# A change to a kernel

A Trainium2 kernel in Tile. Each change is traced through the code before it is run; then its result is given, and at the end why.

## The inputs

From the reference program:

~~~python
D_MODEL = 1024
BATCH = 1
SEQ = 256
DEPTH = 2
CHUNK = 64
N_A_LAYERS = DEPTH // 2
N_B_LAYERS = DEPTH - N_A_LAYERS
A_HEADS = 8
A_HEAD_K = 128
A_HEAD_V = 128
A_QK_WIDTH = A_HEADS * A_HEAD_K
A_V_WIDTH = A_HEADS * A_HEAD_V
A_CONV = 4
A_CONV_WIDTH = 2 * A_QK_WIDTH + A_V_WIDTH
A_IN_WIDTH = 2 * A_QK_WIDTH + 2 * A_V_WIDTH + 2 * A_HEADS
B_HEADS = 16
B_HEAD_DIM = 64
B_WIDTH = B_HEADS * B_HEAD_DIM
LEFT_CHUNKS = 8
BAND = (LEFT_CHUNKS + 1) * CHUNK
REL_CLIP = 256
FFN_DIM = 2816
FFN_CONV = 3
EPS = 1e-6
NEG_INF = -1e30
DEPTH_2 = 1
CTX_LEN = 256
GRID_W = 64
RET_HEADS = 4
RET_DK = 128
RET_DV = 128
RET_CHUNK = 128
RET_W = RET_HEADS * RET_DV
RET_SCALE = RET_DK ** -0.5
ATT_HEADS = 8
ATT_KV_HEADS = 2
ATT_GROUP = ATT_HEADS // ATT_KV_HEADS
ATT_HD = 64
ATT_W = ATT_HEADS * ATT_HD
ATT_SCALE = ATT_HD ** -0.5
Q_BLOCK = 128
MIX_W = RET_W + ATT_W
D_FF = 4 * D_MODEL
ROPE_BASE = 10000.0
RQ_OFF = 0
RK_OFF = RQ_OFF + RET_HEADS * RET_DK
RG_OFF = RV_OFF + RET_W
def setup_inputs(seed=0):
    out = dict(first_inputs(seed))
    for name, value in second_inputs(seed + 1).items():
        if name != "x":
            out[name + "_2"] = value
    return out
def setup_inputs(seed=0):
    import zlib
    import numpy as np
    out = dict(_drawn_inputs(seed))
    spreads = {}
    factors = {'a_out_norm': 4.377,
     'kv_norm': 8.0,
     'b_norm': 8.0,
     'b_rel_bias': 4.945,
     'f_norm': 2.922,
     'f_conv_b': 5.925,
     'final_norm': 2.784,
     'norm1_g_2': 8.0,
     'norm2_g_2': 8.0,
     'ret_gn_g_2': 8.0,
     'q_norm_g_2': 8.0,
     'k_norm_g_2': 8.0,
     'final_norm_g_2': 2.738}
    for name, (base, spread) in spreads.items():
        noise = np.random.default_rng([zlib.crc32(name.encode()), seed]).standard_normal(out[name].shape)
        drawn = base * np.exp(spread * noise) if base else spread * noise
        out[name] = jnp.asarray(drawn.astype(out[name].dtype))
    for name, factor in factors.items():
        out[name] = (out[name] * factor).astype(out[name].dtype)
    return out
~~~

## The kernel

This version passes the check below. Parts that the changes do not touch are left out, as marked.

~~~python
from contextlib import ExitStack, contextmanager
import numpy as np
import concourse.bass as bass
import concourse.tile as tile
from concourse import bacc, mybir
from concourse._compat import with_exitstack
from concourse.bass_utils import run_bass_kernel_spmd
F32 = mybir.dt.float32
F32R = mybir.dt.float32r
AF = mybir.ActivationFunctionType
ALU = mybir.AluOpType
AX = mybir.AxisListType
PSUM = bass.MemoryType.PSUM
S = 256
D = 1024
KD = 8
FF = 2816
KF = 22
FF2 = 4096
EPS = 1e-6
NVW = 1
XGN = (4, 3, 4)
# ... lines 23 to 29 stand in the diff
         "norm1", "norm2", "final2"]
COLS = {}
_off = 0
for _n, _w in [("gains", 72), ("a_conv", 96), ("a_on", 1), ("A_log", 8), ("ba_bias", 1), ("ba_sgn", 1),
               ("f_conv0", 132), ("f_conv1", 132), ("f_b0", 44), ("f_b1", 44), ("b_mod", 48),
               ("gn", 4), ("qg", 64), ("kg", 64), ("rate", 8)]:
    COLS[_n] = (_off, _w)
    _off += _w
NPAR = _off
NPAR0 = COLS["f_conv0"][0]
CMAT = ["tri", "suf", "maskM", "maskA", "lo16"]
def const_mats():
    r = np.arange(128)
    i, j = r[:, None], r[None, :]
    m = {}
    m["tri"] = (i <= j).astype(np.float32)
    m["suf"] = (i > j).astype(np.float32)
    m["maskM"] = (i > j).astype(np.float32)
    m["maskA"] = (j >= i).astype(np.float32)
    m["lo16"] = ((j // 16 % 2 == 0) & (i // 16 == j // 16 + 1)).astype(np.float32)
    return np.ascontiguousarray(np.concatenate([m[n] for n in CMAT], axis=1))
def rope_consts():
# ... lines 52 to 58 left out
    aa = np.concatenate([row[:, None] * af, col[:, None] * af], axis=-1)
# ... lines 60 to 63 left out
    tab = np.concatenate(out, axis=-1)
# ... lines 65 to 75 left out
def prep(x, a_norm, a_w_in, a_conv, a_A_log, a_dt_bias, a_out_norm, a_w_out, kv_norm, w_kv, b_norm,
# ... lines 77 to 96 left out
    d["par"] = np.ascontiguousarray(np.concatenate(parts, axis=1))
    d["cm"] = const_mats()
    d["ident"] = np.eye(128, dtype=np.float32)
# ... lines 100 to 104 left out
    d["w_a"] = units(np.concatenate([w[:, 1024:2048], w[:, 0:1024], w[:, 2048:4096]], axis=1), 256)
# ... lines 106 to 112 left out
    d["w_k"] = units(w_kv[:, :1024], 256)
    d["w_v"] = units(w_kv[:, 1024:], 256)
    d["w_q"] = units(b_w_q[0], 256)
    d["w_bo"] = units(b_w_out[0], 256)
    rb = np.full((128, 16, 384), -1e30, np.float32)
# ... lines 118 to 122 left out
    rb[:64, :, 0:64] = b0[:64, :, 0:64]
    rb[64:, :, 0:128] = b0[64:]
    rb[:64, :, 128:320] = b1[:64, :, 0:192]
    rb[64:, :, 128:384] = b1[64:]
    d["rb"] = rb
# ... lines 128 to 141 left out
def tile_kernel(ctx: ExitStack, tc: tile.TileContext, I: dict, out: bass.AP):
    nc = tc.nc
    V, A, T, G = nc.vector, nc.scalar, nc.tensor, nc.gpsimd
    tables = {AF.Silu: "silu_and_others", AF.Exp: "natural_log_exp_and_others",
              AF.Ln: "natural_log_exp_and_others"}
    state = {"set": None, "last": None}
# ... lines 148 to 150 left out
    def act(out, in_, func, **kw):
        def chain(i):
            if state["last"] is not None:
                tc.add_manual_dep(i.ins, state["last"].name, mybir.DependencyInfo(
                    mybir.DependencyClass.NoSync, mybir.DependencyReason.DATA), reason="table sets")
            state["last"] = i.ins
        name = tables.get(func)
        if name and name != state["set"]:
            chain(A.preload_act_table_set(name))
            state["set"] = name
        i = A.activation(out, in_, func, **kw)
        if name:
            chain(i)
        return i
    cst = ctx.enter_context(tc.tile_pool(name="cst", bufs=1))
    rawp = ctx.enter_context(tc.tile_pool(name="rawp", bufs=3))
    hip = ctx.enter_context(tc.tile_pool(name="hip", bufs=3))
    lop = ctx.enter_context(tc.tile_pool(name="lop", bufs=3))
    hp = ctx.enter_context(tc.tile_pool(name="hp", bufs=1))
    tp = ctx.enter_context(tc.tile_pool(name="tp", bufs=2))
    cur = {}
    pspool = ctx.enter_context(tc.tile_pool(name="ps", bufs=1, space=PSUM))
    used = {b: b for b in range(8)}
    def bank(role):
        b = min(cur["banks"][role], key=used.get)
        used[b] = max(used.values()) + 1
        return f"b{b}"
    def roles(**num):
        free = sorted(used, key=used.get)
        cur["banks"], cur["roles"] = {}, {}
        for role, (n, names) in num.items():
            cur["banks"][role], free = free[:n], free[n:]
            cur["roles"].update({name: role for name in names})
    def axp(shape, name="ax"):
        return pspool.tile(shape, F32, name=name, tag=bank(cur["roles"][name]))
    def mmp(name="mm"):
        return axp([128, 2, S], name)
# ... lines 188 to 191 left out
    def pc(name, i=0, n=1):
        o = COLS[name][0] + i
        return par0[:, o:o + n] if o < NPAR0 else par[:, o - NPAR0:o - NPAR0 + n]
# ... lines 195 to 201 left out
    modp = ctx.enter_context(tc.tile_pool(name="modp", bufs=1))
    mod = modp.tile([128, 48], F32, name="mod", tag="mod")
    modc = modp.tile([128, 16], F32, name="modc", tag="modc")
    ident = modp.tile([128, 128], F32, name="ident", tag="ident")
    def bc_mid(ap, n):
        return ap.unsqueeze(1).to_broadcast([ap.shape[0], n, ap.shape[1]])
    def wload(src, kt, c, parts=1, before=None, dve=False, site=None):
        pool = min(POOLS.get(site, 0), kt)
        raw = rawp.tile([128, kt, c], F32, name="raw", tag="raw")
        hi = hip.tile([128, kt, c], F32R, name="whi", tag="whi")
        lo = lop.tile([128, kt, c], F32R, name="wlo", tag="wlo")
        for i in range(parts):
            ks = slice(i * kt // parts, (i + 1) * kt // parts)
            if before:
                before(i)
            nc.sync.dma_start(out=raw[:, ks], in_=src.rearrange("p (k c) -> p k c", k=kt)[:, ks])
            (V.tensor_copy if dve else A.copy)(hi[:, ks], raw[:, ks])
            cut = (i + 1) * kt // parts - (pool // parts)
            for E, a, b in ((V, i * kt // parts, cut), (G, cut, (i + 1) * kt // parts)):
                if a < b:
                    E.tensor_tensor(out=lo[:, a:b], in0=raw[:, a:b], in1=hi[:, a:b], op=ALU.subtract)
        return hi, lo
    def mm3(ps, lh, ll, rh, rl, first, last):
        T.matmul(ps, lh, rh, start=first, stop=False)
        T.matmul(ps, lh, rl, start=False, stop=False)
        T.matmul(ps, ll, rh, start=False, stop=last)
    def proj_T(w, x, kt=KD, c=256):
        (wh, wl), (xh, xl) = w, x
        ps = mmp()
        for j in range(c // 128):
            for k in range(kt):
                cs = slice(j * 128, j * 128 + 128)
# ... lines 234 to 239 stand in the diff
        for k in range(KD):
            for j in range(2):
                cs = slice(j * 128, j * 128 + 128)
                mm3(pj[j], wh[:, k, cs], wl[:, k, cs], xh[:, k, :], xl[:, k, :], k == 0, k == KD - 1)
        return pj
    def proj_N(w, x):
        (wh, wl), (xh, xl) = w, x
        ps = mmp()
        for t in range(2):
            ts = slice(t * 128, t * 128 + 128)
            for k in range(KD):
                T.matmul(ps[:, t, :], xh[:, k, ts], wh[:, k, :], start=k == 0, stop=False)
                T.matmul(ps[:, t, :], xh[:, k, ts], wl[:, k, :], start=False, stop=False)
                T.matmul(ps[:, t, :], xl[:, k, ts], wh[:, k, :], start=False, stop=k == KD - 1)
        return ps
    def sumsq_add(acc, src, first, scale=None):
        n = src.shape[1]
        dst = acc if first else tp.tile([128, 2, S], F32, name="sq", tag="sq")[:, 0:n]
        if scale is None:
            act(dst, src, AF.Square)
        else:
            for j in range(n):
                act(dst[:, j, :], src[:, j, :], AF.Square, scale=scale[:, j:j + 1])
        if not first:
            V.tensor_tensor(out=acc, in0=acc, in1=dst, op=ALU.add)
    def rstd_of(ps, n, shape, tag="rstd", bufs=1, pool=None, late=False):
        y = tp.tile(shape, F32, name="ry", tag="ry" + tag, bufs=bufs)
        act(y, ps, AF.Ln, bias=epst, scale=1.0 / n)
        act(y, y, AF.Exp, scale=-0.5)
        t = (pool or tp).tile(shape, F32, name="rt", tag="rt" + tag, bufs=bufs)
        if late:
            V.tensor_scalar(out=t, in0=ps, scalar1=-0.5 / n, scalar2=-0.5 * EPS, op0=ALU.mult, op1=ALU.add)
            V.tensor_tensor(out=t, in0=t, in1=y, op=ALU.mult)
            V.tensor_tensor(out=t, in0=t, in1=y, op=ALU.mult)
            V.scalar_tensor_tensor(out=t, in0=t, scalar=1.5, in1=y, op0=ALU.add, op1=ALU.mult)
            return t
        act(t, y, AF.Square)
        V.scalar_tensor_tensor(out=t, in0=ps, scalar=n * EPS, in1=t, op0=ALU.add, op1=ALU.mult)
        V.tensor_scalar(out=t, in0=t, scalar1=-0.5 / n, scalar2=1.5, op0=ALU.mult, op1=ALU.add)
        V.tensor_tensor(out=t, in0=t, in1=y, op=ALU.mult)
        return t
    def fold(acc):
        V.tensor_tensor(out=acc[:, 0, :], in0=acc[:, 0, :], in1=acc[:, 1, :], op=ALU.add)
    def sumsq_last(acc, src, j, scale=None):
        sumsq_add(acc[:, 0:1, :], src, False, scale)
        if not j:
            fold(acc)
    def ones_sum(acc, name="ax"):
        ps = axp([128, S], name)
# ... lines 289 to 292 left out
    def sumsq(src):
        acc = tp.tile([128, 2, S], F32, name="acc", tag="acc", bufs=1)
# ... lines 295 to 298 left out
    xgp = ctx.enter_context(tc.tile_pool(name="xgp", bufs=1))
# ... lines 300 to 302 left out
    def split_gain(xg, src, gcol, ks):
        for k in ks:
            g = gcol[:, k:k + 1]
            act(xg[0][:, k, :], src[:, k, :], AF.Identity, scale=g)
            V.scalar_tensor_tensor(out=xg[1][:, k, :], in0=src[:, k, :], scalar=g,
                                   in1=xg[0][:, k, :], op0=ALU.mult, op1=ALU.subtract)
    def times_rstd(ps, rstd):
        u = tp.tile([128, 2, S], F32, name="un", tag="xn")
        if isinstance(ps, list):
            for j in range(2):
                V.tensor_tensor(out=u[:, j, :], in0=ps[j], in1=rstd, op=ALU.mult)
        else:
            V.tensor_tensor(out=u, in0=ps, in1=bc_mid(rstd, 2), op=ALU.mult)
        return u
    def split_mod(dst, src, rstd, gm, sh):
        xh, xl = dst
        for k in range(KD):
            xn = tp.tile([128, S], F32, name="xm", tag="xn")
            V.scalar_tensor_tensor(out=xn, in0=src[:, k, :], scalar=gm[:, k:k + 1], in1=rstd,
                                   op0=ALU.mult, op1=ALU.mult)
            act(xh[:, k, :], xn, AF.Identity, bias=sh[:, k:k + 1])
            V.scalar_tensor_tensor(out=xl[:, k, :], in0=xn, scalar=sh[:, k:k + 1], in1=xh[:, k, :],
                                   op0=ALU.add, op1=ALU.subtract)
        return xh, xl
    def split_norm(pool, src, rstd, gname, sfx=""):
        xh = pool.tile([128, KD, S], F32R, name="xh", tag="xh" + sfx, bufs=1)
        xl = pool.tile([128, KD, S], F32R, name="xl", tag="xl" + sfx, bufs=1)
        for p in range(4):
            xn = tp.tile([128, 2, S], F32, name="xn", tag="xn")
            for j in range(2):
                k = 2 * p + j
                V.scalar_tensor_tensor(out=xn[:, j, :], in0=src[:, k, :], scalar=gain(gname, k),
                                       in1=rstd, op0=ALU.mult, op1=ALU.mult)
            A.copy(xh[:, 2 * p:2 * p + 2, :], xn)
            (G if p < POOLS.get("X" + gname, 0) else V).tensor_tensor(out=xl[:, 2 * p:2 * p + 2, :], in0=xn, in1=xh[:, 2 * p:2 * p + 2, :],
                            op=ALU.subtract)
        return xh, xl
    def residual(h, u, ps, gate, js=(0, 1)):
# ... lines 341 to 349 left out
    def take(h, u, pj, gate, nxt, xg, acc, js=(0, 1)):
# ... lines 351 to 357 left out
    def out_start(wname, x):
        w = wload(I[wname][0], KD, 256, site=f"{wname}0")
        pj = [mmp(), mmp()]
        seen = []
        def feed(*ks):
            for k in ks:
                seen.append(k)
                for j in range(2):
                    cs = slice(j * 128, j * 128 + 128)
                    mm3(pj[j][:, j, :], w[0][:, k, cs], w[1][:, k, cs], x[0][:, k, :], x[1][:, k, :],
                        len(seen) == 1, len(seen) == KD)
            return pj
        return feed
    def out_residual(wname, x, h, gate=None, nxt=None, xg=None, first=None):
        xg = xg or xg_tiles()
        acc = tp.tile([128, 2, S], F32, name="acc", tag="acc", bufs=1)
        xh, xl = x
        if first:
            take(h, 0, first, gate, nxt, xg, acc)
        for u in range(1 if first else 0, 4):
            pj = [mmp()] * 2 if u < 3 else [mmp(), mmp()]
            wh, wl = wload(I[wname][u], KD, 256, site=f"{wname}{u}")
            for j in range(2):
                for k in range(KD):
                    cs = slice(j * 128, j * 128 + 128)
# ... lines 383 to 389 left out
    def delta(h):
# ... lines 391 to 394 left out
        with tc.tile_pool(name="dr", bufs=1, space=bass.MemoryType.DRAM) as dr, \
                tc.tile_pool(name="ph0", bufs=1) as ph, tc.tile_pool(name="ph0b", bufs=2) as pb:
            xg = xg_tiles()
# ... lines 398 to 413 left out
            rstd = rstd_fin(sumsq(h))
# ... lines 415 to 427 left out
            sm = [128, 2, 16]
# ... lines 429 to 492 left out
            kT = ph.tile([128, 8, S], F32, name="kT", tag="kT")
            qT = ph.tile([128, 8, S], F32, name="qT", tag="qT")
# ... lines 495 to 500 left out
            Pa = ph.tile(sys_, F32, name="P", tag="P")
            G.memset(Pa, 0.0)
            Xa = ph.tile([64, 16, 64], F32, name="X", tag="X")
# ... lines 504 to 507 left out
            Mt, at = {}, {}
# ... lines 509 to 511 left out
            def decays(hg, c):
                rp = axp(kv4, "rp")
                cs = slice(c * 128, c * 128 + 128)
                for hh in range(4):
                    T.matmul(rp[:, hh, :], gsel[:, hg * 4 + hh, cs], rows16[1][:, cs], start=True, stop=True)
                a = ph.tile(kv4, F32, name="at", tag=f"at{c}{hg}")
# ... lines 518 to 529 left out
            def query(u):
                ps = proj_T(wload(I["w_a"][4 + u], KD, 256, dve=True, site=f"a{4 + u}"), cur["x"])
                act(qT[:, 2 * u:2 * u + 2, :], conv4(ps, 2 * u), AF.Silu)
            def key(u):
                w = (w0, w1)[u] if u < 2 else wload(I["w_a"][u], KD, 256, site=f"a{u}")
                un = times_rstd(proj_T(w, xg), rstd)
                act(kT[:, 2 * u:2 * u + 2, :], conv4(un, 8 + 2 * u), AF.Silu)
# ... lines 537 to 581 left out
                tri_ = ph.tile([128, 16, 16], F32, name="T", tag="bar")
# ... lines 583 to 600 left out
            def inside(hg):
                for c in range(2):
                    kq = axp(kv4, "kq")
                    for hh in range(4):
                        cs = slice(c * 128, c * 128 + 128)
# ... lines 606 to 628 left out
            def upper16():
                pp = axp(blk, "pp")
# ... lines 631 to 647 left out
            def upper32():
                pp = axp(blk, "pp")
# ... lines 650 to 661 left out
            def upper64(c):
                pp = axp([64, 8, 64], "pp")
# ... lines 664 to 666 left out
            def value(u):
                ps = proj_T(vw.get(u) or wload(I["w_a"][8 + u], KD, 256, site=f"a{8 + u}"), cur["x"])
                y = conv4(ps, 16 + 2 * u)
                vs = y
                act(vs, y, AF.Silu)
                vp = axp([128, 2, 2, 128], "vp")
                for j in range(2):
                    for c in range(2):
                        T.transpose(vp[:, c, j, :], vs[:, j, c * 128:c * 128 + 128], ident)
                for j in range(2):
                    for c in range(2):
                        hd = 2 * u + j
                        act(bv[:, c, hd, :], vp[:, c, j, :], AF.Identity, scale=br[:, c, hd:hd + 1])
# ... lines 680 to 708 left out
            def normed(hg, c):
# ... lines 710 to 712 left out
                V.tensor_tensor(out=sq, in0=sq, in1=grp(qT, c, hg), op=ALU.add)
                ss = axp(kv4, "sp" if c else "op")
                T.matmul(ss, ones, sq, start=True, stop=True)
                r = tp.tile(kv4, F32, name="orr", tag="xn")
                act(r, ss, AF.Ln, bias=epsq, scale=1.0 / 128)
                act(r, r, AF.Exp, scale=-0.5)
                V.tensor_tensor(out=o, in0=o, in1=r, op=ALU.mult)
            yh = ph.tile([128, KD, S], F32R, name="yh", tag="P")
            yl = ph.tile([128, KD, S], F32R, name="yl", tag="bv")
            feeds = []
            def outputs(hg):
                for c in range(2):
                    r = at[c, hg]
                    V.scalar_tensor_tensor(out=r, in0=r, scalar=pc("a_on"), in1=grp(zs, c, hg),
                                           op0=ALU.mult, op1=ALU.mult)
                    A.copy(grp(yh, c, hg), r)
                    V.tensor_tensor(out=grp(yl, c, hg), in0=r, in1=grp(yh, c, hg), op=ALU.subtract)
                if not feeds:
                    feeds.append(out_start("w_ao", (yh, yl)))
                return feeds[0](*range(4 * hg, 4 * hg + 4))
            gp = {}
            steps.update(G=lambda u: gp.update({u: gate(u)}), S=lambda u: gated(u, gp[u]), N=normed,
                         O=lambda g: gp.update(first=outputs(g)))
            for step in LORDER.split():
                if step in steps:
                    steps[step]()
                else:
                    steps[step[0]](*[int(c) for c in step[1:]])
            return out_residual("w_ao", (yh, yl), h, nxt=gain("f_norm0", 0, 8), first=gp["first"])
    def conv_ffn(h, acc, xg, l, nxt, also, also_up, done=None):
        roles(mm=(7, ("mm",)), a=(1, ("ax",)))
        with tc.tile_pool(name=f"pf{l}", bufs=1) as ph, tc.tile_pool(name=f"pf{l}b", bufs=2) as pb:
            ps = proj_first(wload(I[f"w_up{l}"][0], KD, 256, site=f"up{l}0"), xg)
            rstd = rstd_fin(acc)
            x = split_norm(ph, h, rstd, f"f_norm{l}")
            hh_ = ph.tile([128, KF, S], F32R, name="hidh", tag="hidh")
            hl_ = ph.tile([128, KF, S], F32R, name="hidl", tag="hidl")
            for c in range(KF):
                if c:
                    ps = proj_T(wload(I[f"w_up{l}"][c], KD, 256, site=f"up{l}{c}"), xg if c < XGN[l] else x)
                if c < XGN[l]:
                    ps = times_rstd(ps, rstd)
                y = pb.tile([128, 2, S], F32, name="fy", tag="fy")
                for j in range(2):
                    ch = j * KF + c
                    act(y[:, j, :], ps[:, j, :], AF.Identity, scale=pc(f"f_conv{l}", 88 + ch),
                                 bias=pc(f"f_b{l}", ch))
                    for s in range(1, 3):
                        V.scalar_tensor_tensor(out=y[:, j, s:], in0=ps[:, j, :S - s],
                                               scalar=pc(f"f_conv{l}", (2 - s) * 44 + ch),
                                               in1=y[:, j, s:], op0=ALU.mult, op1=ALU.add)
                sg = pb.tile([128, S], F32, name="fsg", tag="fsg")
# ... lines 765 to 767 left out
                cur["at"] = A.copy(hh_[:, c, :], sg)
                E.tensor_tensor(out=hl_[:, c, :], in0=sg, in1=hh_[:, c, :], op=ALU.subtract)
                also_up(c)
            return down(f"w_dn{l}", 11, (hh_, hl_), h, nxt=nxt, also=also and (lambda i: also(ph, i)),
                        done=done)
    def down(wname, kt, x, h, gate=None, nxt=None, also=None, done=None):
        if not done:
            xg = xg_tiles() if nxt is not None else None
            acc = tp.tile([128, 2, S], F32, name="acc", tag="acc", bufs=1)
        xh, xl = x
        for u in range(4):
            pj = [mmp(), mmp()] if u in (0, 3) else [mmp()] * 2
            for i in range(4):
                j, b = (i // 2, i % 2) if u else (i % 2, i // 2)
                wh, wl = wload(I[wname][2 * (2 * u + j) + b], kt, 128, site=f"{wname}{4 * u + i}")
                if also:
                    also(4 * u + i)
                for k in range(kt):
                    kk = b * kt + k
                    mm3(pj[j][:, j, :], wh[:, k, :], wl[:, k, :], xh[:, kk, :], xl[:, kk, :],
                        kk == 0, kk == 2 * kt - 1)
                js = () if not b or u < 3 and not j else (j,) if u == 3 else (0, 1)
                if js and done:
                    residual(h, u, pj, gate, js)
                    done(2 * u + js[0], len(js))
                elif js:
                    take(h, u, pj, gate, nxt, xg, acc, js)
        return None if done else (h, acc, xg)
    def chunk_attention(h, acc, xg):
        roles(mm=(3, ("mm",)), s=(2, ("sp",)), p=(2, ("pp",)), o=(1, ("op", "ax")))
        with tc.tile_pool(name="pa", bufs=1) as ph, tc.tile_pool(name="pab", bufs=2) as pb:
            ps0 = proj_first(wload(I["w_k"][0], KD, 256, site="k0"), xg)
            rstd = rstd_fin(acc)
            rcol = ph.tile([128, 2], F32, name="rcol", tag="rcol")
            rps = axp([128, 2])
            for t in range(2):
                T.matmul(rps[:, t:t + 1], rstd[0:1, 128 * t:128 * t + 128], ones[0:1, 0:1],
                         start=True, stop=True)
            V.tensor_copy(rcol, rps)
            xq = split_norm(ph, h, rstd, "b_norm", "q")
            kT = ph.tile([128, 8, S], F32, name="kT1", tag="kT1")
            qT = ph.tile([128, 8, S], F32, name="qT1", tag="qT1")
# ... lines 810 to 884 stand in the diff
            raw = pool.tile([128, D], F32, name="mraw", tag="mraw", bufs=3)
            after(nc.sync.dma_start(out=raw, in_=I["w_mod"][j]), cur["at"])
            if j < 16:
                junk = tp.tile([128, D], mybir.dt.bfloat16, name="junk", tag="sq")
                V.scalar_tensor_tensor(out=junk, in0=raw, scalar=1.0, in1=cb["cc"], op0=ALU.mult,
                                       op1=ALU.mult, accum_out=modc[:, j:j + 1])
# ... lines 891 to 899 stand in the diff
    def mod_gain(pool, gname, m, i):
        gm = pool.tile([128, 8], F32, name="gm", tag="gm" + gname + str(i))
        V.scalar_tensor_tensor(out=gm, in0=m[:, 8 * i:8 * i + 8], scalar=1.0, in1=gain(gname, 0, 8),
                               op0=ALU.add, op1=ALU.mult)
        return gm
    cx = {}
# ... lines 906 to 911 stand in the diff
        fold(acc)
        cx["x"] = split_mod(xg_tiles(), cT, rstd_fin(acc), mod_gain(ph, "norm1", modc, 1), modc)
    def context(ph):
        cx["kT"] = ph.tile([128, 4, S], F32, name="ckT", tag="ckT")
        cx["v"] = ph.tile([128, 2, 512], F32, name="cv", tag="ckv")
        cx["kall"] = ph.tile([128, 512], F32, name="kall", tag="kall")
        cx["vall"] = ph.tile([128, 4, 128], F32, name="vall", tag="vall")
    def tok_transpose(dst, src, n, name="tt"):
        ps = axp([128, n, S], name)
        for j in range(n):
            for t in range(2):
                T.transpose(ps[:, j, t * 128:t * 128 + 128], src[:, t, j * 128:j * 128 + 128], ident)
        A.copy(dst, ps)
    def head_rstd(pool, ps, n, tag):
        sq = tp.tile([128, 2, n * 64], F32, name="hsq", tag="sq")
        act(sq, ps, AF.Square)
        ss = pool.tile([128, 2, n], F32, name="hss", tag="hss" + tag)
        V.tensor_reduce(out=ss, in_=sq.rearrange("p t (n d) -> p t n d", d=64), axis=AX.X, op=ALU.add)
        return rstd_of(ss, 64, [128, 2, n], "h" + tag)
    def rope(pool, ps, cos, sin, n, d, r=None):
# ... lines 932 to 938 left out
        o = pool.tile([128, 2, n * d], F32, name="rot", tag="rot", bufs=2)
        o4 = o.rearrange("p t (n d) -> p t n d", d=d)
        V.tensor_tensor(out=o4, in0=x, in1=cos.unsqueeze(2).to_broadcast(shp), op=ALU.mult)
        b = tp.tile(shp, F32, name="rb", tag="sq")
        hs = [128, 2, n, hf]
        V.tensor_tensor(out=b[:, :, :, 0:hf], in0=x[:, :, :, hf:d],
                        in1=sin[:, :, 0:hf].unsqueeze(2).to_broadcast(hs), op=ALU.mult)
        V.tensor_tensor(out=b[:, :, :, hf:d], in0=x[:, :, :, 0:hf],
                        in1=sin[:, :, hf:d].unsqueeze(2).to_broadcast(hs), op=ALU.mult)
        V.tensor_tensor(out=o4, in0=o4, in1=b, op=ALU.add)
        return o
    def second(h, accs, mx):
        with tc.tile_pool(name="pt", bufs=1) as ph, tc.tile_pool(name="ptb", bufs=2) as pb:
            roles(mm=(2, ("mm",)), t=(1, ("tt", "ax")), s=(2, ("sp", "rs")), p=(2, ("pp", "ro", "rt")),
# ... lines 953 to 964 left out
            gm = mod_gain(ph, "norm1", mod, 1)
            V.tensor_tensor(out=gm, in0=gm, in1=gain("final_norm", 0, 8), op=ALU.mult)
            x2 = [mx.tile([128, KD, S + 2], F32R, name=n, tag=n) for n in ("x2h", "x2l")]
            x = split_mod([t[:, :, 0:S] for t in x2], h, r2, gm, mod)
# ... lines 969 to 971 left out
            for u in range(2):
                ps = proj_N(wload(I["w_in2"][2 + u], KD, 256, site=f"c{2 + u}"), cx["x"])
                k = pb.tile([128, 2, 256], F32, name="ck", tag="rot")
                A.copy(k, ps)
                tok_transpose(cx["kT"][:, 2 * u:2 * u + 2, :], k, 2)
            for u in range(2):
                ps = proj_N(wload(I["w_in2"][4 + u], KD, 256, site=f"c{4 + u}"), cx["x"])
                A.copy(cx["v"][:, :, 256 * u:256 * u + 256], ps)
            ps = proj_N(wload(I["w_in2"][10], KD, 256, site="c10"), cx["x"])
            A.copy(cx["vall"][:, 0:2, :], ps[:, :, 128:256])
            r = head_rstd(ph, ps[:, :, 0:128], 2, "k")
            kc = pb.tile([128, 2, 2, 64], F32, name="kc", tag="rot")
            V.tensor_tensor(out=kc, in0=ps[:, :, 0:128].rearrange("p t (n d) -> p t n d", d=64),
                            in1=r.unsqueeze(3).to_broadcast([128, 2, 2, 64]), op=ALU.mult)
            kg4 = pc("kg", 0, 64).unsqueeze(1).to_broadcast([128, 4, 64])
# ... lines 987 to 991 left out
            for tab, gn in ((qtab, "qg"), (ktab, "kg")):
                for o in (0, 32):
                    V.tensor_tensor(out=tab[:, 0, :, o:o + 32], in0=acos[:, :, o:o + 32],
                                    in1=bc_mid(pc(gn, o, 32), 2), op=ALU.mult)
                    V.tensor_tensor(out=tab[:, 1, :, o:o + 32], in0=asin[:, :, o:o + 32],
                                    in1=bc_mid(pc(gn, 32 - o, 32), 2), op=ALU.mult)
# ... lines 998 to 1002 left out
            act(y, pc("rate", 0, 8), AF.Exp)
            V.tensor_scalar(out=u1, in0=y, scalar1=-1.0, scalar2=1.0, op0=ALU.mult, op1=ALU.add)
            V.scalar_tensor_tensor(out=y, in0=u1, scalar=-1.0, in1=y, op0=ALU.add, op1=ALU.add)
# ... lines 1006 to 1021 left out
            oh = xgp.tile([128, KD, S], F32R, name="oh", tag="xgh")
            ol = xgp.tile([128, KD, S], F32R, name="ol", tag="xgl")
# ... lines 1024 to 1064 left out
            def retention(hd):
# ... lines 1066 to 1074 left out
                vc = slice(128 * hd, 128 * hd + 128)
# ... lines 1076 to 1100 left out
            def attention(pr, t):
                if not t:
                    ops[pr] = axp([128, S], "op")
                op = ops[pr]
                pts = []
                for e in range(2):
                    es = slice(64 * e, 64 * e + 64)
                    sp = axp([128, 512], "sp")
                    T.matmul(sp, aqT[es, pr, 128 * t:128 * t + 128], cx["kall"][es, :],
                             start=True, stop=True)
                    mx = pb.tile([128, 1], F32, name="mx2", tag="mx2", bufs=4)
                    V.tensor_reduce(out=mx, in_=sp, axis=AX.X, op=ALU.max)
                    V.tensor_scalar(out=mx, in0=mx, scalar1=-0.125, scalar2=None, op0=ALU.mult)
                    s = pb.tile([128, 512], F32, name="s2", tag="s2", bufs=3)
                    sm = pb.tile([128, 1], F32, name="sm2", tag="sm2", bufs=4)
                    act(s, sp, AF.Exp, bias=mx, scale=0.125, accum_out=sm)
                    V.reciprocal(sm, sm)
                    V.tensor_scalar(out=s, in0=s, scalar1=sm, scalar2=None, op0=ALU.mult)
                    pp = axp([128, 4, 128], "pp")
                    for j in range(4):
                        T.transpose(pp[:, j, :], s[:, 128 * j:128 * j + 128], ident)
                    pt = pb.tile([128, 4, 128], F32, name="pt2", tag=f"pt2{e}")
                    A.copy(pt, pp)
                    pts.append(pt)
                for j in range(4):
                    for e in range(2):
                        es = slice(64 * e, 64 * e + 64)
                        T.matmul(op[es, 128 * t:128 * t + 128], cx["vall"][:, j, es], pts[e][:, j, :],
                                 start=j == 0, stop=j == 3)
                if t:
                    A.copy(oh[:, 4 + pr, :], op)
                    V.tensor_tensor(out=ol[:, 4 + pr, :], in0=op, in1=oh[:, 4 + pr, :], op=ALU.subtract)
            gm2 = mod_gain(mx, "norm2", mod, 4)
            feed = None
            run = {"D": ret_decay, "G": ret_gate, "K": ret_qk, "V": ret_v, "Q": att_q, "R": retention, "A": attention}
            for step in ORDER.split():
                if step[0] == "F":
                    feed = feed or out_start("w_o2", (oh, ol))
                    first = feed(*[int(c) for c in step[1:]])
                else:
                    att_kv() if step == "KV" else run[step[0]](*[int(c) for c in step[1:]])
            x2 = [mx.tile([128, KD, S + 2], F32R, name=n, tag=n) for n in ("x2h", "x2l")]
            sh = mod[:, 24:32].unsqueeze(2).to_broadcast([128, KD, 2])
            A.copy(x2[0][:, :, S:S + 2], sh)
            V.tensor_tensor(out=x2[1][:, :, S:S + 2], in0=sh, in1=x2[0][:, :, S:S + 2], op=ALU.subtract)
            h, acc, _ = out_residual("w_o2", (oh, ol), h, mod[:, 16:24], gm2, [t[:, :, 0:S] for t in x2], first)
            return h, acc, x2, gm2
    def mlp(h, acc, xg, gm2):
        roles(mm=(7, ("mm",)), a=(1, ("ax",)))
        with tc.tile_pool(name="pm", bufs=1) as ph:
            pj = proj_first(wload(I["w_f1"][0], KD, 256, site="f10"), xg, S + 2)
            rstd = rstd_fin(acc)
            x = split_mod(xg_tiles(), h, rstd, gm2, mod[:, 24:32])
            hh_ = ph.tile([128, 32, S], F32R, name="hidh", tag="hidh")
            hl_ = ph.tile([128, 32, S], F32R, name="hidl", tag="hidl")
            for u in range(16):
                us = slice(2 * u, 2 * u + 2)
                r = tp.tile([128, 2, S], F32, name="rl", tag="sq")
                if u < XGN[2]:
                    if u:
                        pj = proj_first(wload(I["w_f1"][u], KD, 256, site=f"f1{u}"), xg, S + 2)
                    for j in range(2):
                        b = ph.tile([128, 1], F32, name="shb", tag="shb", bufs=2)
                        V.tensor_copy(b, pj[j][:, S:S + 1])
                        V.tensor_tensor(out=r[:, j, :], in0=pj[j][:, 0:S], in1=rstd, op=ALU.mult)
                        act(r[:, j, :], r[:, j, :], AF.Relu, bias=b)
                else:
                    act(r, proj_T(wload(I["w_f1"][u], KD, 256, site=f"f1{u}"), x), AF.Relu)
                act(r, r, AF.Square)
                A.copy(hh_[:, us, :], r)
                V.tensor_tensor(out=hl_[:, us, :], in0=r, in1=hh_[:, us, :], op=ALU.subtract)
            def done(k0, n):
                ks = slice(k0, k0 + n)
                if k0 == 7:
                    act(acc[:, 1, :], h[:, 7, :], AF.Square)
                elif n == 1:
                    sumsq_last(acc, h[:, ks, :], 0)
                else:
                    sumsq_add(acc, h[:, ks, :], k0 == 0)
                for k in range(k0, k0 + n):
                    act(h[:, k, :], h[:, k, :], AF.Identity, scale=gain("final2", k))
            acc = tp.tile([128, 2, S], F32, name="acc", tag="acc", bufs=1)
            down("w_f2", 16, (hh_, hl_), h, mod[:, 40:48], done=done)
            ss = axp([128, S])
            for i in range(2):
                T.matmul(ss, ones, acc[:, i, :], start=i == 0, stop=i == 1)
            rstd = rstd_of(ss, D, [128, S], late=True)
            for p in range(4):
                us = slice(2 * p, 2 * p + 2)
                (G if p == 1 else V).tensor_tensor(out=h[:, us, :], in0=h[:, us, :], in1=bc_mid(rstd, 2), op=ALU.mult)
                nc.sync.dma_start(out=out[:, us, :], in_=h[:, us, :])
    h, acc, xg = delta(h)
    with tc.tile_pool(name="macc", bufs=1) as mp:
        cb = {}
        for n in ("c", "cc"):
# ... lines 1196 to 1204 stand in the diff
        def done(k0, n):
            hs = h[:, k0:k0 + n, :]
            for a, g in zip(accs, (None, gain("final_norm", k0, n))):
                if n > 1:
                    sumsq_add(a, hs, k0 == 0, g)
# ... lines 1210 to 1217 stand in the diff
def build(d, out_shape):
    nc = bacc.Bacc("TRN2", target_bir_lowering=False, num_devices=1)
    I = {k: nc.dram_tensor(k, v.shape, mybir.dt.from_np(v.dtype), kind="ExternalInput").ap()
         for k, v in d.items()}
    o = nc.dram_tensor("out_0_dram", out_shape, F32, kind="ExternalOutput").ap()
    with tile.TileContext(nc) as tc:
        tile_kernel(tc, I, o)
    return nc
def kernel(**inputs):
    d = prep(**{k: np.asarray(v) for k, v in inputs.items()})
    nc = build(d, (128, KD, S))
    r = run_bass_kernel_spmd(nc, [d], core_ids=[0])
    o = r.results[0]["out_0_dram"]
    return np.ascontiguousarray(o.transpose(2, 1, 0)).reshape(1, S, D)
~~~

## The check

Each version is built for the chip and then run in the instruction-level simulator with its race detector on. The run must end, and the outputs must be finite and agree with the reference within bounds. A version can fail by a data race, a semaphore race, a deadlock, NaN or inf, wrong values, a read of memory that it has not written, or a refusal by the build. The simulator fills memory that was never written with NaN and refuses most reads of bytes that still belong to an earlier tile. Tile gives a tile its slot at its first write; tiles of one tag take their slots in the order in which the code first writes them, while other ready work may be reordered; a deadlock over slots is found when the kernel is built.

## Change 1, to the kernel above

~~~diff
--- before.py
+++ after.py
@@ -23,7 +23,7 @@
 PARTS = 4
 KROLE = "rp:a,kp:z,kk:p,kq:p,vp:a"
 LORDER = "K0 T0 K1 D01 D00 K2 X T1 T2 D10 D11 K3 T3 B M00 M10 M01 M11 I Q0 Q1 Q2 Q3 J C0 V2 C1 W L1 V0 U1 V1 L3 V3 U3 L6 G0 U6 G1 G3 S0 S3 S1 u0 w0 G2 s0 u1 o0 w1 s1 v0 v1 p0 S2 N00 N01 o1 p1 O0 N10 N11 O1"
-L1ORDER = "P0 P1 P2 H0 H2 H3 H1 H5 P3 H4 F01235 H6 H7 F4 F67"
+L1UNITS = "K0 V0 K1 V1 Q0 Q1 K2 Q2 V2 K3 Q3 V3"
 POOLS = {}
 ORDER = "D0 K0 G0 V1 K1 G1 KV K2 D1 V0 R0 D2 Q0 R1 K3 A10 A11 D3 A00 A01 Q1 R2 R3 A20 A21 A30 A31 F01234567"
 GAINS = ["a_norm", "f_norm0", "f_norm1", "kv_norm", "b_norm", "final_norm",
@@ -234,6 +234,23 @@
                 mm3(ps[:, j, :], wh[:, k, cs], wl[:, k, cs], xh[:, k, :], xl[:, k, :],
                     k == 0, k == kt - 1)
         return ps
+    def steps_T(w, x, ps, c=256):
+        (wh, wl), (xh, xl) = w, x
+        for j in range(c // 128):
+            for k in range(KD):
+                cs = slice(j * 128, j * 128 + 128)
+                mm3(ps[:, j, :], wh[:, k, cs], wl[:, k, cs], xh[:, k, :], xl[:, k, :],
+                    k == 0, k == KD - 1)
+                yield
+    def steps_N(w, x, ps):
+        (wh, wl), (xh, xl) = w, x
+        for t in range(2):
+            ts = slice(t * 128, t * 128 + 128)
+            for k in range(KD):
+                T.matmul(ps[:, t, :], xh[:, k, ts], wh[:, k, :], start=k == 0, stop=False)
+                T.matmul(ps[:, t, :], xh[:, k, ts], wl[:, k, :], start=False, stop=False)
+                T.matmul(ps[:, t, :], xl[:, k, ts], wh[:, k, :], start=False, stop=k == KD - 1)
+                yield
     def proj_first(w, x, n=S):
         (wh, wl), (xh, xl) = w, x
         pj = [mmp().rearrange("p a b -> p (a b)")[:, 0:n] for _ in range(2)]
@@ -810,75 +827,96 @@
             vt = ph.tile([128, 2, D], F32, name="vt", tag="vt")
             oh = ph.tile([128, KD, S], F32R, name="oh", tag="oh")
             ol = ph.tile([128, KD, S], F32R, name="ol", tag="ol")
-            def project_k(u):
+            for j in range(2):
+                V.tensor_tensor(out=kT[:, j, :], in0=ps0[j], in1=rstd, op=ALU.mult)
+            def key(u):
+                ps = mmp()
+                yield from steps_T(wload(I["w_k"][u], KD, 256, site=f"k{u}"), xg, ps)
                 for j in range(2):
-                    if not u:
-                        ps = ps0[j]
-                    elif not j:
-                        ps = proj_T(wload(I["w_k"][u], KD, 256, site=f"k{u}"), xg)
-                    cur["at"] = V.tensor_tensor(out=kT[:, 2 * u + j, :], in0=ps[:, j, :] if u else ps, in1=rstd,
-                                                op=ALU.mult)
-            def project(u):
-                ps = proj_T(wload(I["w_q"][u], KD, 256, site=f"q{u}"), xq)
-                cur["at"] = A.copy(qT[:, 2 * u:2 * u + 2, :], ps)
-                bg(1)
-                ps = proj_N(wload(I["w_v"][u], KD, 256, site=f"v{u}"), xg)
+                    V.tensor_tensor(out=kT[:, 2 * u + j, :], in0=ps[:, j, :], in1=rstd, op=ALU.mult)
+            def query(u):
+                ps = mmp()
+                yield from steps_T(wload(I["w_q"][u], KD, 256, site=f"q{u}"), xq, ps)
+                A.copy(qT[:, 2 * u:2 * u + 2, :], ps)
+            def value(u):
+                ps = mmp()
+                yield from steps_N(wload(I["w_v"][u], KD, 256, site=f"v{u}"), xg, ps)
                 for t in range(2):
-                    cur["at"] = act(vt[:, t, 256 * u:256 * u + 256], ps[:, t, :], AF.Identity,
-                                    scale=rcol[:, t:t + 1])
-            def heads(cn):
+                    act(vt[:, t, 256 * u:256 * u + 256], ps[:, t, :], AF.Identity, scale=rcol[:, t:t + 1])
+            def products():
+                for step in L1UNITS.split()[1:]:
+                    yield from {"K": key, "Q": query, "V": value}[step[0]](int(step[1]))
+            stream = products()
+            def fill(n):
+                for _ in range(n):
+                    next(stream, None)
+            es = [slice(0, 64), slice(64, 128)]
+            prob = {}
+            def scores(cn):
                 rb = pb.tile([128, 2, 384], F32, name="rb", tag="rb")
                 nc.sync.dma_start(out=rb, in_=I["rb"][:, 2 * cn:2 * cn + 2, :])
-                pts = []
+                sps = [axp([128, 384], "sp") for _ in range(2)]
+                for q, n in ((0, 128), (128, 256)):
+                    for e, pr in enumerate(es):
+                        T.matmul(sps[e][:, q:q + n], qT[pr, cn, q:q + 128], kT[pr, cn, 0:n],
+                                 start=True, stop=True)
+                prob[cn] = []
                 for e in range(2):
-                    pr = slice(64 * e, 64 * e + 64)
-                    sp = axp([128, 384], "sp")
-                    T.matmul(sp[:, 0:128], qT[pr, cn, 0:128], kT[pr, cn, 0:128], start=True, stop=True)
-                    T.matmul(sp[:, 128:384], qT[pr, cn, 128:256], kT[pr, cn, :], start=True, stop=True)
-                    s = pb.tile([128, 384], F32, name="s", tag="s", bufs=3)
-                    V.scalar_tensor_tensor(out=s, in0=sp, scalar=0.125, in1=rb[:, e, :],
+                    s = pb.tile([128, 384], F32, name="s", tag="s", bufs=4)
+                    V.scalar_tensor_tensor(out=s, in0=sps[e], scalar=0.125, in1=rb[:, e, :],
                                            op0=ALU.mult, op1=ALU.add)
                     mx = pb.tile([128, 2], F32, name="mx", tag="mx", bufs=4)
-                    V.tensor_reduce(out=mx[:, 0:1], in_=s[:, 0:128], axis=AX.X, op=ALU.max)
-                    V.tensor_reduce(out=mx[:, 1:2], in_=s[:, 128:384], axis=AX.X, op=ALU.max)
-                    V.tensor_scalar(out=mx, in0=mx, scalar1=-1.0, scalar2=None, op0=ALU.mult)
                     sm = pb.tile([128, 2], F32, name="sm", tag="sm", bufs=4)
-                    act(s[:, 0:128], s[:, 0:128], AF.Exp, bias=mx[:, 0:1], accum_out=sm[:, 0:1])
-                    act(s[:, 128:384], s[:, 128:384], AF.Exp, bias=mx[:, 1:2],
-                                 accum_out=sm[:, 1:2])
+                    for i, c in enumerate((slice(0, 128), slice(128, 384))):
+                        V.tensor_reduce(out=mx[:, i:i + 1], in_=s[:, c], axis=AX.X, op=ALU.max, negate=True)
+                        act(s[:, c], s[:, c], AF.Exp, bias=mx[:, i:i + 1], accum_out=sm[:, i:i + 1])
                     V.reciprocal(sm, sm)
-                    V.tensor_scalar(out=s[:, 0:128], in0=s[:, 0:128], scalar1=sm[:, 0:1], scalar2=None,
-                                    op0=ALU.mult)
-                    V.tensor_scalar(out=s[:, 128:384], in0=s[:, 128:384], scalar1=sm[:, 1:2], scalar2=None,
-                                    op0=ALU.mult)
+                    for i, c in enumerate((slice(0, 128), slice(128, 384))):
+                        V.tensor_scalar(out=s[:, c], in0=s[:, c], scalar1=sm[:, i:i + 1], scalar2=None,
+                                        op0=ALU.mult)
+                    prob[cn].append(s)
+            pts = {}
+            def transposed(cn):
+                pts[cn] = []
+                for e in range(2):
                     pp = axp([128, 384], "pp")
                     for j in range(3):
-                        T.transpose(pp[:, 128 * j:128 * j + 128], s[:, 128 * j:128 * j + 128], ident)
+                        T.transpose(pp[:, 128 * j:128 * j + 128], prob[cn][e][:, 128 * j:128 * j + 128], ident)
                     pt = pb.tile([128, 384], F32, name="pt", tag=f"pt{e}")
                     A.copy(pt, pp)
-                    pts.append(pt)
+                    pts[cn].append(pt)
+            def weighted(cn):
                 op = axp([128, S], "op")
-                for e in range(2):
-                    pr = slice(64 * e, 64 * e + 64)
-                    vc = slice(cn * 128 + 64 * e, cn * 128 + 64 * e + 64)
-                    T.matmul(op[pr, 0:128], vt[:, 0, vc], pts[e][:, 0:128], start=True, stop=True)
-                    T.matmul(op[pr, 128:256], vt[:, 0, vc], pts[e][:, 128:256], start=True, stop=False)
-                    T.matmul(op[pr, 128:256], vt[:, 1, vc], pts[e][:, 256:384], start=False, stop=True)
-                cur["at"] = A.copy(oh[:, cn, :], op)
+                for q, t, c, first, last in ((0, 0, 0, True, True), (128, 0, 128, True, False),
+                                             (128, 1, 256, False, True)):
+                    for e, pr in enumerate(es):
+                        vc = slice(cn * 128 + 64 * e, cn * 128 + 64 * e + 64)
+                        T.matmul(op[pr, q:q + 128], vt[:, t, vc], pts[cn][e][:, c:c + 128],
+                                 start=first, stop=last)
+                A.copy(oh[:, cn, :], op)
                 V.tensor_tensor(out=ol[:, cn, :], in0=op, in1=oh[:, cn, :], op=ALU.subtract)
-            for u in range(4):
-                project_k(u)
-            feed = None
-            for step in L1ORDER.split():
-                n = [int(c) for c in step[1:]]
-                if step[0] == "P":
-                    project(*n)
-                elif step[0] == "H":
-                    heads(*n)
-                    bg(1 - n[0] % 2)
-                else:
-                    feed = feed or out_start("w_bo", (oh, ol))
-                    first = feed(*n)
+            with tc.manual_schedule(engines={mybir.EngineType.PE}):
+                fill(64)
+                feed = None
+                for n in range(8):
+                    scores(n)
+                    if n == 7:
+                        feed = out_start("w_bo", (oh, ol))
+                        feed(0, 1, 2, 3, 4)
+                    else:
+                        fill(5)
+                    if n:
+                        transposed(n - 1)
+                        feed(5) if feed else fill(4)
+                        weighted(n - 1)
+                    else:
+                        fill(4)
+                    if n < 7:
+                        fill(7)
+                transposed(7)
+                feed(6)
+                weighted(7)
+                first = feed(7)
             return out_residual("w_bo", (oh, ol), h, nxt=gain("f_norm1", 0, 8), first=first)
     def modulation(pool, cb, order):
         for j in order:
@@ -891,9 +929,6 @@
             V.scalar_tensor_tensor(out=raw, in0=raw, scalar=1.0, in1=cb["c"], op0=ALU.mult,
                                    op1=ALU.mult, accum_out=mod[:, j:j + 1])
             yield
-    def mod_end():
-        V.tensor_tensor(out=modc, in0=modc, in1=pc("b_mod", 0, 16), op=ALU.add)
-        V.tensor_tensor(out=mod, in0=mod, in1=pc("b_mod", 0, 48), op=ALU.add)
     def bg(n):
         for _ in range(n):
             next(cur["bg"], None)
@@ -906,6 +941,7 @@
     def context_split(ph):
         cT = ph.tile([128, KD, S], F32, name="cT", tag="xh")
         nc.sync.dma_start(out=cT, in_=I["ctxT"])
+        V.tensor_tensor(out=modc, in0=modc, in1=pc("b_mod", 0, 16), op=ALU.add)
         acc = ph.tile([128, 2, S], F32, name="cacc", tag="cacc")
         for p in range(4):
             sumsq_add(acc, cT[:, 2 * p:2 * p + 2, :], p == 0)
@@ -1196,9 +1232,9 @@
             cb[n] = mp.tile([128, D], F32, name=n + "b", tag=n + "b")
             nc.sync.dma_start(out=cb[n], in_=I[n + "b"])
             act(cb[n], cb[n], AF.Silu)
-        cur["bg"] = modulation(mp, cb, [*range(16, 34), *range(0, 16), *range(34, 48)])
+        cur["bg"] = modulation(mp, cb, [*range(16, 32), *range(0, 9), *range(32, 44), *range(9, 16), *range(44, 48)])
         h, acc, xg = conv_ffn(h, acc, xg, 0, gain("kv_norm", 0, 8),
-                              lambda ph, i: bg(i % 2), lambda i: bg(i < 18))
+                              lambda ph, i: bg(i > 1 and i % 3 != 2), lambda i: bg(i < 16))
         h, acc, xg = chunk_attention(h, acc, xg)
         nx = ctx.enter_context(tc.tile_pool(name="nx", bufs=1, side="right"))
         accs = [p.tile([128, 2, S], F32, name="acc", tag="acc", bufs=1) for p in (tp, nx)]
@@ -1210,8 +1246,9 @@
                 else:
                     sumsq_last(a, hs, k0 % 2, g)
         conv_ffn(h, acc, xg, 1, None,
-                             lambda ph, i: (mod_end(), context_split(ph)) if i == 6 else None,
-                             lambda i: bg(i < 18), done)
+                             lambda ph, i: context_split(ph) if i == 9 else bg(i < 7 or i > 11),
+                             lambda i: bg(i < 12), done)
+        V.tensor_tensor(out=mod, in0=mod, in1=pc("b_mod", 0, 48), op=ALU.add)
     with tc.tile_pool(name="mx", bufs=1) as mx:
         h, acc, xg, gm2 = second(h, accs, mx)
         mlp(h, acc, xg, gm2)
~~~

### Trace

**Step 1. Hunks in order.**
- Hunk 1: `L1ORDER` goes and `L1UNITS` comes, twelve unit names.
- Hunk 2: adds the generators `steps_T` and `steps_N`, which write `ps` and read weight tiles plus `x`.
- Hunk 3: `chunk_attention` is rewritten. It touches `kT`, `qT`, `vt`, `oh`, `ol`, role banks `mm` (3), `sp` (2), `pp` (2), `op` (1), and tags `s` (bufs 3 to 4), `pt0`, `pt1`. It adds `tc.manual_schedule` for PE, and removes the `bg` calls there.
- Hunk 4: `mod_end` goes.
- Hunk 5: the `modc` bias add moves into `context_split`.
- Hunk 6: the modulation order and the two layer-0 callbacks change.
- Hunk 7: the layer-1 callbacks change, and the `mod` bias add follows `conv_ffn`.

**Step 2. Is every modulation column made, and in time?** The order has 16 + 9 + 12 + 7 + 4 = 48 columns. Layer 0 calls `bg(i < 16)`, 16 trips, giving 16..31. Its down pass has `i > 1 and i % 3 != 2`, true for i = 3, 4, 6, 7, 9, 10, 12, 13, 15: 9 trips, giving 0..8. Layer 1 up gives 12 trips, columns 32..43. Layer 1 down has i = 0..6 (7 trips, 9..15) and i = 12..15 (4 trips, 44..47). The sum is 48. In `modulation` the `yield` stands after both accumulations of a column, so each `next` finishes one column.

`context_split` runs at i = 9, after columns 0..15 of `modc` exist. Its new line `V.tensor_tensor(out=modc, in0=modc, in1=pc("b_mod", 0, 16), op=ALU.add)` therefore reads written bytes. The `mod` add comes after the 48th column and before `second`. This part closes.

**Step 3. How much does one `next` on the attention stream do?** `steps_T` ends its inner body with
`mm3(...)` and then `yield`. It has 2 × 8 = 16 yields, and the sixteenth follows the last product. In `query`:
`yield from steps_T(wload(I["w_q"][u], ...), xq, ps)` and then `A.copy(qT[:, 2 * u:2 * u + 2, :], ps)`.
The copy is reached only when the generator is resumed after the sixteenth yield. So a unit's evacuation is emitted on the 17th `next`, together with the first step of the following unit. `steps_N` has 2 × 8 = 16 yields and behaves alike.

**Step 4. First trip: what has `fill(64)` emitted?** `L1UNITS.split()[1:]` is V0 K1 V1 Q0 Q1 K2 Q2 V2 K3 Q3 V3, eleven units. The `next` numbers are:
- V0 1–16, K1 17–32, V1 33–48, Q0 49–64.
- Q1 65–80, K2 81–96, Q2 97–112, V2 113–128.
- K3 129–144, Q3 145–160, V3 161–176.

Evacuations come at the following number: V0 at 17, K1 at 33, V1 at 49, Q0 at 65.

After `fill(64)` the stream is suspended at Q0's sixteenth yield. Q0's products are in PSUM, but `A.copy(qT[:, 0:2, :], ps)` has not been emitted. The next call is `scores(0)`, which emits
`T.matmul(sps[e][:, q:q + n], qT[pr, cn, q:q + 128], kT[pr, cn, 0:n], ...)` with cn = 0.
Who wrote `qT[:, 0, :]` before this? The K0 loop writes only `kT[:, j, :]`, and `key` and `value` write `kT` and `vt`. The only writer printed for `qT` is `query`, whose copy is at `next` 65. That `next` is the first trip of `fill(5)`, after `scores(0)`. Dependencies are taken in the order in which the code emits instructions, so the late copy is a write after the read and cannot supply it. The tile has had no write at all at this point, so it does not even own a slot. This read is of memory never written.

**Step 5. Could the manual schedule or a hidden line cure it?** `tc.manual_schedule(engines={mybir.EngineType.PE})` covers PE, and the matmul already follows the code's order there. Keeping that order does not bring the ScalarE copy forward. The lines left out just before this hunk hold the tile declarations; any write of `qT` in them cannot be seen, and the query projection itself is printed. The question stays open against the kernel.

**Step 6. Middle trips.** `scores(n)` runs after 64 + 16n nexts.
- `scores(1)` at 80 reads `qT[:, 1]`, copied at 65, and `kT[:, 1]` from K0: written.
- `scores(2)` at 96 needs Q1, copied at 81, and K1 at 33: written.
- `scores(4)` at 128 needs K2 at 97 and Q2 at 113: written.
- `scores(6)` at 160 needs K3 at 145, which is there, and Q3 at 161, which is not. So `qT[:, 6]` is read unwritten as well, though the tile now has a slot.

**Step 7. Last trip.** The fills total 64 + 7 × (5 + 4 + 7) = 176 nexts, exactly the yields of eleven units. At n = 7 the branches call `feed` and no `fill`. The 177th `next` never comes, so V3's `act(vt[:, t, 768:1024], ...)` is never emitted. `weighted(6)` reads `vt` from column 768, and `weighted(7)` from 896: bytes never written. By contrast `weighted(4)` at n = 5 needs V2, evacuated at 129, and it runs after at least 144 nexts, so that one is sound.

**Step 8. Banks and slots.** Two `sp` tiles are open together in two banks of the role. Each is read by the bias-and-scale operation before `scores(n + 1)` writes again. Two `pp` banks serve e = 0 and 1, and one `op` bank is read by the copy and subtract before the next trip. The three `mm` banks carry one running unit plus the one being evacuated, and at n = 7 the two output tiles. V3's tile has no reader, so nothing holds its bank but its own matmuls. No cycle appears. `s` with four slots holds two heads in `prob[n - 1]` and two in `prob[n]`, which fits.

**Step 9. Accumulation and operands.** In `weighted`, the two e groups sit on partitions 0–63 and 64–127, different quadrants. For each e the q = 128 pair follows a finished q = 0 group, and `start=True` clears bits without erasing data. The interleaving is safe by the Trainium skill's PSUM page, which gives the zero region as bank × quadrants written. `negate=True` on `V.tensor_reduce` replaces the separate multiply by −1. The Trainium skill does not say whether that argument is legal.

**Step 10. Weighing.** The modulation counts hold, and the banks hold. The stream is one `next` short at three places: Q0 before `scores(0)`, Q3 before `scores(6)`, and V3 for ever. The first is certain on every schedule and is met first, since `qT` is read before any write. The forecast is failure by a read of memory never written. Should that read be let through, NaN would follow from the filled bytes.

Verdict before the run: it reads memory that it has not written, or goes out of bounds (chance of passing: 3 in 100).

### Result

The version read memory that it had not written, or went out of bounds.

~~~text
RuntimeError: Attempt to read data for sbuf tensor qT1_4700 (id: 427) accessed memory that's potentially conflicting with
  - hidh_2404 (line 765, id: 212)
~~~

## Trying a fix

Step 4 found this: `qT1_4700` (id 427) is `qT`, read by `scores(0)` before its first write, over bytes of `hidh_2404` (line 765, id 212). Steps 6 and 7 add `scores(6)` and V3. One more priming `next` puts all three evacuations ahead of their readers.

~~~diff
--- before.py
+++ after.py
@@ -897,5 +897,5 @@
                 V.tensor_tensor(out=ol[:, cn, :], in0=op, in1=oh[:, cn, :], op=ALU.subtract)
             with tc.manual_schedule(engines={mybir.EngineType.PE}):
-                fill(64)
+                fill(65)
                 feed = None
                 for n in range(8):
~~~

`scores(n)` now follows 65 + 16n resumptions: Q0 is copied at 65, Q3 at 161, just before their readers. The total becomes 177, so V3 is evacuated in the last `fill(7)`, before `weighted(6)`. The matmuls gain only an earlier Q1 step, in its own `mm` bank; no tile or slot is added. What remains is a value or ordering fault in the rewritten softmax, such as `negate=True`, which the first read may have hidden. Chance of passing: 89 in 100.

The patched version passed the check.

The run confirms that one more priming `next` suffices in simulation; the patched version was not run on a chip. The patch cures the two late evacuations and the one that was never emitted, and gives up no part of the change. "gain only an earlier Q1 step" is false: every later step of the stream also moves one `next` earlier against the attention. The copy still trails its unit's last product by one `next`. `negate=True` ran within this pass, not alone.

## Why change 1 failed

The rule comes from the code: a generator stops at `yield`, and lines after its last `yield` run only on a further `next`. A consumer's program position must therefore follow that extra `next`, not merely the last product. Before the change, `project` called `proj_T` and then `A.copy` in one piece, ahead of `heads`.

The output on a chip would be wrong (not run): the products take leftover bytes as queries, and V3's values never reach `vt`.

The trace in hindsight. Step 4 decided it, on the count from Step 3, and Steps 6 and 7 hold for the two further faults, which the one patch also closes. Step 10 is false in "NaN would follow from the filled bytes": the message shows that the bytes belonged to `hidh`, so leftover hidden values, not the fill, would be read. The recounted 48 columns and evacuation numbers hold.

The doubt over `negate=True` is settled as far as build and simulator go, since the patched version keeps it. Step 5 is false in saying that lines just before the hunk are left out: the listing prints the declaration of `qT`, and the diff goes on from there with `vt`. No hidden line stands between them, so the question was not open.

To carry over. When straight-line work becomes a generator advanced by fixed counts, check whether the copy after the last `yield` falls inside the count or on the next call, for every consumer and at the end of the stream.
